# A change to a kernel

A Trainium2 kernel in Tile. Each change is traced through the code before it is run; then its result is given, and at the end why.

## The inputs

From the reference program:

~~~python
D_MODEL = 1024
BATCH = 1
SEQ = 2048
DEPTH = 2
DEC_BATCH = 1
DEC_SEQ = 64
PAST_LEN = 256
CHUNK = 64
HEAD_DIM = 64
N_HEADS_A = 16
N_KV_A = 2
WINDOW_A = 128
PAST_CHUNKS_A = WINDOW_A // CHUNK
N_HEADS_B = 16
PAST_CHUNKS_B = 8
REL_CLIP_B = 128
T5_BUCKETS = 32
T5_MAX_DIST = 128
WIDTH_A = N_HEADS_A * HEAD_DIM
WIDTH_B = N_HEADS_B * HEAD_DIM
IN_A = 2 * WIDTH_A + 2 * N_KV_A * HEAD_DIM
IN_B = 2 * WIDTH_B + 2 * N_HEADS_B * HEAD_DIM
EPS = 1e-6
NEG_INF = -1e30
kernel_name = 'hybrid_streaming_swa_sink_chunkband_step'
_drawn_inputs = setup_inputs
def setup_inputs(seed: int = 0) -> dict:
    key = jax.random.key(seed)
    ks = jax.random.split(key, 20)
    f32 = jnp.float32
    la = min(WINDOW_A, PAST_LEN)
    lb = min(PAST_CHUNKS_B * CHUNK, PAST_LEN)
    nrm = lambda k, shape, s=1.0: (jax.random.normal(k, shape, f32) * s).astype(f32)
    return {
        'x_prompt': nrm(ks[0], (BATCH, SEQ, D_MODEL)),
        'x_sample': nrm(ks[1], (DEC_BATCH, DEC_SEQ, D_MODEL)),
        'cache_k_a': nrm(ks[2], (DEC_BATCH, la, N_KV_A, HEAD_DIM)),
        'cache_v_a': nrm(ks[3], (DEC_BATCH, la, N_KV_A, HEAD_DIM)),
        'cache_k_b': nrm(ks[4], (DEC_BATCH, lb, N_HEADS_B, HEAD_DIM)),
        'cache_v_b': nrm(ks[5], (DEC_BATCH, lb, N_HEADS_B, HEAD_DIM)),
        't5_table': nrm(ks[6], (T5_BUCKETS, N_HEADS_A), 0.3),
        'norm_a': 1.0 + nrm(ks[7], (D_MODEL,), 0.02),
        'w_in_a': nrm(ks[8], (D_MODEL, IN_A), D_MODEL ** -0.5),
        'q_norm_a': 1.0 + nrm(ks[9], (HEAD_DIM,), 0.02),
        'k_norm_a': 1.0 + nrm(ks[10], (HEAD_DIM,), 0.02),
        'sinks_a': nrm(ks[11], (N_HEADS_A,), 0.5),
        'w_out_a': nrm(ks[12], (WIDTH_A, D_MODEL), WIDTH_A ** -0.5),
        'norm_b': 1.0 + nrm(ks[13], (D_MODEL,), 0.02),
        'w_in_b': nrm(ks[14], (D_MODEL, IN_B), D_MODEL ** -0.5),
        'q_norm_b': 1.0 + nrm(ks[15], (HEAD_DIM,), 0.02),
        'k_norm_b': 1.0 + nrm(ks[16], (HEAD_DIM,), 0.02),
        'rel_bias_b': nrm(ks[17], (N_HEADS_B, 2 * REL_CLIP_B + 1), 0.3),
        'w_out_b': nrm(ks[18], (WIDTH_B, D_MODEL), WIDTH_B ** -0.5),
    }
def setup_inputs(seed=0):
    import zlib
    import numpy as np
    out = dict(_drawn_inputs(seed))
    spreads = {}
    factors = {'t5_table': 2.804,
     'norm_a': 2.834,
     'q_norm_a': 8.0,
     'sinks_a': 64.0,
     'norm_b': 2.726,
     'q_norm_b': 8.0,
     'rel_bias_b': 4.377}
    for name, (base, spread) in spreads.items():
        noise = np.random.default_rng([zlib.crc32(name.encode()), seed]).standard_normal(out[name].shape)
        drawn = base * np.exp(spread * noise) if base else spread * noise
        out[name] = __import__('jax').numpy.asarray(drawn.astype(out[name].dtype))
    for name, factor in factors.items():
        out[name] = (out[name] * factor).astype(out[name].dtype)
    return out
~~~

## The kernel

This version passes the check below. Parts that the changes do not touch are left out, as marked.

~~~python
import math
from contextlib import ExitStack
import concourse.bass as bass
import concourse.tile as tile
from concourse import mybir
from concourse.masks import make_identity
# ... lines 7 to 12 stand in the diff
P = 128
D = 1024
KC = 8
SEQ = 2048
TS = 64
TOK = SEQ + TS
UT = 256
NU = SEQ // UT
NT = SEQ // P
NO = 8
OT = TOK // NO
HD = 64
CA = 128
CB = 256
EPS = 1e-6
BIG = 1e30
VL = 383
WB = 3
XB = 4
# ... lines 32 to 38 stand in the diff
FR = 0.6
KEEP = [1, 1] + [0] * (NU - 1)
PACE_B = 2.45
# ... lines 42 to 47 stand in the diff
    tc: tile.TileContext,
    x0: bass.AP,
    x0_rows: bass.AP,
    w_kv_a: bass.AP,
    w_qg_a: bass.AP,
    w_o_a: bass.AP,
    w_in_b: bass.AP,
    w_o_b: bass.AP,
# ... lines 56 to 77 left out
):
    nc = tc.nc
    cp = ctx.enter_context(tc.tile_pool(name="cp", bufs=1))
    sb = ctx.enter_context(tc.tile_pool(name="sb", bufs=2))
    pp = ctx.enter_context(tc.tile_pool(name="pp", bufs=2, space=bass.MemoryType.PSUM))
    dr = ctx.enter_context(tc.tile_pool(name="dr", bufs=1, space=bass.MemoryType.DRAM))
    uid = [0]
    def const(shape, name, dt=F32):
        return cp.tile(shape, dt, tag=name, name=name)
    def t(tag, shape, bufs=2, dt=F32):
        uid[0] += 1
        return sb.tile(shape, dt, tag=tag, name=f"{tag}_{uid[0]}", bufs=bufs)
    def psum(tag, cols, bufs, pool=None):
        uid[0] += 1
        return (pool or pp).tile([P, cols], F32, tag=tag, name=f"{tag}_{uid[0]}", bufs=bufs)
    scores_pool = [None]
    psum_a = psum_b = lambda tag, cols, bufs: psum(tag, cols, bufs, scores_pool[0])
    load = nc.sync.dma_start
    store = nc.sync.dma_start
    ident = const([P, P], "ident")
    make_identity(nc, ident)
    ones = const([P, 2], "ones")
# ... lines 100 to 102 left out
    gain = const([P, 2, KC], "gain")
# ... lines 104 to 108 left out
    sink = const([P, 16], "sink")
    nsink = const([P, 16], "nsink")
    tab = const([P, 16], "tab")
    held = {}
    def constants():
        load(qkg, qk_gain)
        load(sink, sinks.partition_broadcast(P))
        load(tab[:32], t5_table)
        held["oh"] = oh = t("row", [P, VL], 2)
        load(oh[:32, :VL], t5_onehot)
        load(kgr, k_gain_row.partition_broadcast(P))
        nc.vector.tensor_scalar(qsc, qkg[:, 0:2], -1.0, 1.0, op0=ALU.mult, op1=ALU.mult)
# ... lines 121 to 126 stand in the diff
        tc.add_manual_dep(
            x, anchor.name,
            mybir.DependencyInfo(mybir.DependencyClass.NoSync, mybir.DependencyReason.DATA),
            reason="order",
        )
    def bias_vectors_a():
        oh = held["oh"]
        ps = psum("tp", 512, 1)
        nc.tensor.matmul(ps[:16, :VL], tab[:32, :16], oh[:32, :VL], start=True, stop=True)
        held["va"] = va = t("row", [P, VL], 2)
        nc.vector.tensor_scalar(va[:16, :VL], ps[:16, :VL], -1.0, 1.0, op0=ALU.mult, op1=ALU.mult)
# ... lines 138 to 147 left out
    def spread(layer, q):
        for h in range(4 * q, 4 * q + 4):
            row = t("row", [P, VL], 2)
# ... lines 151 to 156 left out
    def bias_tile(layer, head):
# ... lines 158 to 165 left out
        src = skew[layer, head, 0, 127:128]
        load(near, bass.AP(tensor=src.tensor, offset=src.offset, ap=[[VL - 1, P], [1, 256]]))
# ... lines 168 to 171 left out
    def spread_first():
        for h in (0, 2):
            row = t("ph", [P, 5, 256], 2, F32R).bitcast(F32).rearrange("p a b -> p (a b)")
            row = row[:, : 2 * VL].rearrange("p (h v) -> p h v", v=VL)
            src = vec[0, h]
# ... lines 177 to 180 left out
        src = skew[0, 0, 0, 127:128]
        load(b, bass.AP(tensor=src.tensor, offset=src.offset, ap=[[VL - 1, P], [P * VL, 4], [1, 256]]))
# ... lines 183 to 185 left out
    def copy_caches(i):
        dst, src, n = (
            (ka_s, ck_a_rows[0], 64), (va_s, ck_a_rows[1], 64),
            (kb_s, ck_b_rows[0], 192), (vb_s, ck_b_rows[1], 192),
        )[i]
        behind(store(dst[0:n, :], src[64 : 64 + n, :]).ins, held["last"])
    units = [(u, UT, [(2 * u, 0, P), (2 * u + 1, P, P)]) for u in range(NU)]
    units.append((NU, TS, [(NT, 0, TS)]))
# ... lines 194 to 200 stand in the diff
        def __init__(self):
            self.queue, self.anchors, self.cost, self.lazy = [], {}, 0.0, False
        def put(self, cost, fn, urgent=False, lazy=False, weights=False):
            it = Item()
            it.fn, it.cost, it.urgent, it.weights = fn, cost, urgent, weights
            if urgent:
                self.queue.insert(sum(q.urgent for q in self.queue), it)
            else:
                self.queue.append(it)
# ... lines 210 to 213 left out
        def anchor(self, *instructions):
            for r in instructions:
                self.anchors[r.ins.engine] = r.ins
# ... lines 217 to 233 left out
        def drain(self, budget, most=KC):
            for it in list(self.queue):
                if budget <= 0:
                    break
                if it.fn is None or it.weights and most == 0:
                    continue
                most -= it.weights
                budget -= it.cost
                self.run(it)
        def share(self, least, parts, few):
# ... lines 244 to 250 stand in the diff
            for c in range(KC // J):
                chunks.append((src[c // 2, :, J * (c % 2) : J * (c % 2 + 1), :], C, J, J * c))
        spare = 3 if len(specs) > 1 else 0
        def fetch():
            c = len(raws)
            if c < len(chunks):
                src, C, J, _ = chunks[c]
                if spare and c % 2 and c > WB:
                    raw = t("p", [P, 640], 3)[:, :512]
                else:
                    raw = t("wraw", [P, 512], WB)
                rv = raw.rearrange("p (k c) -> p k c", k=J)
                held["w"] = load(rv, src).ins
                raws.append(rv)
        def split(i, w):
# ... lines 266 to 284 stand in the diff
            return fn
        ws, todo = [], []
        for i, (_, C, J, k0) in enumerate(chunks):
            if k0 == 0:
                ws.append([])
            w = Item()
            todo.append((i, w))
            for j in range(J):
                ws[-1].append((w, j))
        def emit(m=len(chunks)):
            while len(raws) < min(WB + spare, len(chunks)):
                fetch()
            for _ in range(min(m, len(todo))):
                i, w = todo.pop(0)
                w.item = bg.put(0.66, split(i, w), lazy=filler.n > 0, weights=True)
        return ws, fetch, emit
    def weights_of(w, k):
        wt, j = w[k]
        bg.run(wt.item)
        return wt.h[:, j, :], wt.l[:, j, :]
    def parts_of(xx, T, joint):
        if joint:
# ... lines 307 to 313 stand in the diff
        def kept(c):
# ... lines 315 to 322 stand in the diff
            c = len(raws)
            if c < 4:
                raw = t("xraw", [P, 2 * OT], XB)
                rv = raw[:, : 2 * T].rearrange("p (k s) -> p k s", k=2)
                held["last"] = load(rv, src[:, 2 * c : 2 * c + 2, o : o + T]).ins
                raws.append(rv)
        def split(c):
            def fn():
# ... lines 331 to 344 stand in the diff
                        behind(cast.ins, held["first"])
                    if c == 3:
# ... lines 347 to 353 stand in the diff
        def square(c):
            def fn():
                s2 = t("res", [P, 2 * OT], 2)[:, : 2 * T].rearrange("p (k s) -> p k s", k=2)
                sq = nc.scalar.activation(s2, raws[c], AF.Square)
                if lead is not None and c > 0:
                    behind(sq.ins, held["wh"])
                held["square"] = sq.ins
                part = t("o1" if x.sum else "G", [P, 256])
                nc.vector.tensor_tensor(part[:, :T], s2[:, 0], s2[:, 1], op=ALU.add)
                if x.sum:
                    nc.vector.tensor_tensor(x.sum[0][:, :T], x.sum[0][:, :T], part[:, :T], op=ALU.add)
# ... lines 365 to 368 left out
        for _ in range(XB):
# ... lines 370 to 377 left out
    rr = [const([P, NT + 1], f"rms{l}") for l in range(2)]
    def token_scales(unit, x, ps):
# ... lines 380 to 383 left out
        _, T, tiles = unit
        sums_to_scales(0, tiles[0][0], [part[:, i * P : (i + 1) * P] for i in range(len(tiles))], ps)
    def sums_to_scales(layer, tt, parts, ps):
        w = len(parts)
        for i, part in enumerate(parts):
            nc.tensor.matmul(ps[:, 2 * i : 2 * i + 2], part, ones, start=True, stop=True)
        v = t("ms", [P, 8])
        nc.vector.tensor_scalar(
            v[:, : 2 * w], ps[:, : 2 * w], 1.0 / D, EPS, op0=ALU.mult, op1=ALU.add
        )
        nc.gpsimd.tensor_tensor(
            rr[layer][:, tt : tt + w],
            v[:, : 2 * w].rearrange("p (i e) -> p i e", e=2)[:, :, 0],
# ... lines 397 to 402 stand in the diff
        tt = tiles[0][0]
        acc = t("ms", [P, 8])
        for i, (_, t0, n) in enumerate(tiles):
            r0 = (tt + i) * P
            for h in range(2):
                raw = t("xraw", [P, 2 * OT], XB)
                for d in range(0, P, n):
                    load(raw[d : d + n, 0:512], x0_rows[r0 : r0 + n, 512 * h : 512 * h + 512])
                s2 = t("res", [P, 2 * OT], 2)
                nc.scalar.activation(
                    s2[:, 0:512], raw[:, 0:512], AF.Square, accum_out=acc[:, 2 * i + h : 2 * i + h + 1],
# ... lines 414 to 419 left out
    def project(tile_, xc, w, C, res, ps=None):
        tt, t0, n = tile_
        ps = ps or psum("pj", 512, 2)
        for k in range(KC):
            wh, wl = weights_of(w, k)
            xh, xl = xc.parts[k // 2]
# ... lines 426 to 432 left out
            else:
                xh, xl = (a[:, k % 2, t0 : t0 + n] for a in (xh, xl))
# ... lines 435 to 442 left out
    def evacuate(layer, tt, n, ps, C, G, b=None):
        a = t("pa", [P, 384], 4)
        pieces = [(a[:, : C - G], ps[:, : C - G])]
        if G:
            out = a
            if b is None:
                b = t("pb", [P, 256], 5)
                out = a, b
            pieces.append((b[:, :G], ps[:, C - G : C]))
        else:
            out = a
        sc = rr[layer][:, tt : tt + 1]
        for dst, src in pieces:
            if n == P:
                held["evac"] = nc.scalar.activation(dst, src, AF.Identity, scale=sc).ins
            else:
                nc.scalar.activation(dst[:n], src[n:], AF.Identity, scale=sc[n:])
        if n < P:
            for dst, src in pieces:
                nc.vector.scalar_tensor_tensor(
# ... lines 463 to 468 stand in the diff
        pieces = [
# ... lines 470 to 476 stand in the diff
            for d, c in pieces:
                w = d.shape[1]
                nc.vector.scalar_tensor_tensor(
                    d, ps[lo, c : c + w], sc[lo], low[:, c : c + w], op0=ALU.mult, op1=ALU.add
                )
            split_v(TS, a[lo, 256:384], VS[:, 2])
        return a, bg.put(1.6, sums, True)
    def head_norm(n, src):
        H = src.shape[1] // HD
        f = []
        def squares():
# ... lines 488 to 490 left out
            for h in range(H):
                c = slice(h * HD, (h + 1) * HD)
                nc.vector.tensor_tensor_reduce(
                    out=sq[:n, c], in0=src[:, c], in1=src[:, c], op0=ALU.mult, op1=ALU.add,
                    scale=1.0, scalar=HD * EPS, accum_out=fv[:, h : h + 1],
                )
            nc.gpsimd.tensor_tensor(fv, fv, mhalf[:n, :H], op=ALU.pow)
        def scale():
# ... lines 499 to 502 left out
    def gate(n, g):
        def fn():
# ... lines 505 to 507 left out
            nc.vector.scalar_tensor_tensor(g, e[:n, :W], 1.0, g, op0=ALU.add, op1=ALU.mult)
        return [bg.put(0.3, fn)]
    def split_v(n, src, vt):
        sv = src.rearrange("p (h d) -> p h d", d=HD)
        nc.scalar.copy(vt[:n, :, 0:HD], sv)
        nc.gpsimd.tensor_tensor(vt[:n, :, HD:P], sv, vt[:n, :, 0:HD].bitcast(F32), op=ALU.subtract)
    def store_kv(layer, rows, kn, v, kdst, vdst):
        def fn():
            ko = t("ko", [P, 2 * HD], 1)
            nc.gpsimd.tensor_tensor(ko[rows], kn, kgr[rows, layer, :], op=ALU.mult)
            store(kdst, ko[rows])
            store(vdst, v)
# ... lines 520 to 537 stand in the diff
        st = t("res", [P, 2 * OT], 2)
        raw, r2, rv = st[:, 0:256], st[:, 128:256], st[:, 256:512]
        load(raw[:, :C], ktsrc)
        if both:
            split_to(KSA[0:64, 0:C], KSA[64:128, 0:C], raw[0:64, :C])
            split_to(KSB[64:128, 0:C], KSB[0:64, 0:C], raw[64:128, :C])
        else:
            load(r2[0:64, :C], ktsrc[64:128, :])
            split_to(KSA[0:64, 0:C], KSA[64:128, 0:C], raw[0:64, :C])
            split_to(KSB[0:64, 0:C], KSB[64:128, 0:C], r2[0:64, :C])
        rvv = rv[:, : C].rearrange("p (c h d) -> p c h d", h=2, d=HD)
# ... lines 549 to 552 left out
    def transpose(out, in_):
        n = in_.shape[0]
        nc.tensor.transpose(out, in_, ident[:n, :n])
# ... lines 556 to 568 left out
    class Filler:
# ... lines 570 to 572 left out
        def add(self, prefetch, weights, gen, early=True):
# ... lines 574 to 576 left out
        def step(self):
# ... lines 578 to 601 left out
            if not self.attending:
                bg.drain(FR * c)
# ... lines 604 to 609 left out
    def layer_a():
        items = []
        st = Item()
        st.w, st.x, st.bias, st.emit = {}, {}, {}, {}
        def add_unit(qd, place, unit):
            u, T, tiles = unit
            mine = []
# ... lines 617 to 621 left out
            def prefetch():
                lead = None
                if qd == 0 and u == 0:
                    (st.wkv, st.w[0]), lead, st.emit[0] = load_weights(0, (w_kv_a, 256), (w_qg_a[0], 512))
                cache = None if qd < KEEP[u] else xs[0]
# ... lines 627 to 641 left out
            def take_kv(it, ps):
                tt, t0, n = it.tile
                last = u == NU
# ... lines 645 to 652 left out
            def take_qg(it, ps):
                tt, t0, n = it.tile
# ... lines 655 to 686 left out
            def gen():
# ... lines 688 to 695 left out
                for it in mine:
                    if qd == 0 and not heads_up:
                        out = []
                        c = yield from project(it.tile, xc, st.wkv, 256, out)
                        if u == 1 and it is mine[0]:
                            token_scales(unit, xc, psum("o", 512, 1))
                        take_kv(it, out[0])
                        if u == 1:
                            row_scales(order[it.tile[0]])
                        yield c
# ... lines 706 to 711 stand in the diff
                        if qd == 2 and place == 0:
                            bias_vectors_b()
                            keep(1)
                        if qd == 2 and 1 <= place <= 4:
                            spread(1, place - 1)
                        if qd == 3 and 1 <= place <= 4:
                            copy_caches(place - 1)
                    yield c
            for it in mine:
                filler.total += 8 * (2 if it.tile[2] < P else 3) * (512 if qd else 768) / 2400
# ... lines 722 to 727 left out
        for qd in range(4):
            for place, unit in enumerate(order[2:5] + order[:2] + order[5:] if qd == 1 else order):
                add_unit(qd, place, unit)
        def keys(it):
            for q in it.knorm:
                bg.run(q)
            tt, t0, n = it.tile
            tp = psum_a("sa", 512, 4)[:, :n]
# ... lines 736 to 748 left out
        def turned(it, done):
            tp = psum("tp", 512, 1)
# ... lines 751 to 766 left out
        def queries(it, tp):
# ... lines 768 to 772 left out
            src = [tp[r].rearrange("p (j s) -> p j s", j=2) for r in halves]
# ... lines 774 to 777 left out
        def lows(it):
            d1, d2, src = it.low
# ... lines 780 to 789 left out
        def scores(it):
            for q in it.todo:
                bg.run(q)
            qd = it.qd
            u = it.unit[0]
            tt, t0, n = it.tile
# ... lines 796 to 801 left out
            K = (KA, KB)[kv]
            if u == NU:
                K = (KSA, KSB)[kv]
                k0, nk, b0 = 0, CA + TS, 0
                it.vts = [(VS[:, 0, kv], P), (VS[:TS, 1, kv], TS)]
            elif tt == 0:
                k0, nk, b0 = 0, P, P
                it.vts = [(VT[:, 0, kv], P)]
            else:
                k0, nk, b0 = (tt - 1) * P, 2 * P, 0
# ... lines 812 to 814 left out
            for h in range(4):
                if h % 2 == 0:
                    S = psum_a("sa", 512, 4)
# ... lines 818 to 823 left out
            for j in range(2):
# ... lines 825 to 834 left out
                for h in (2 * j, 2 * j + 1):
                    ex = nc.scalar.activation(
                        pv[:n, h % 2, : nk + 1], pv[:n, h % 2, : nk + 1], AF.Exp,
                        scale=-1.0, bias=nm[:n, h : h + 1], accum_out=sm[:n, h : h + 1],
# ... lines 839 to 848 left out
        def values(it):
            qd = it.qd
            tt, t0, n = it.tile
            ph = t("ph", [P, 5, 256], 2, F32R)
            pl = t("pl", [P, 5, 256], 2, F32R)
            hi, lo = [], []
            for c, (vt, kn) in enumerate(it.vts):
                PT = psum_a("sa", 512, 4)
# ... lines 857 to 862 left out
        def outputs(it):
            qd = it.qd
            tt, t0, n = it.tile
            hi, lo = it.hi, it.lo
# ... lines 867 to 879 left out
        def pipeline():
            N = len(items)
            for i in range(-3, N + 1):
# ... lines 883 to 893 left out
                if 0 <= i - 1:
                    values(items[i - 1])
                    bg.share(AL, AP_, 3)
                if 0 <= i + 2 < N and items[i + 2].qd == 0:
                    filler.to(c0 + 0.6 * (end - c0))
                    keys(items[i + 2])
                filler.to(c0 + 0.8 * (end - c0))
                turned(items[i + 2] if 0 <= i + 2 < N else None, items[i - 1] if 0 <= i - 1 else None)
                filler.to(c0 + 0.95 * (end - c0))
                if 0 <= i - 1:
                    outputs(items[i - 1])
# ... lines 905 to 915 stand in the diff
        o1 = t("o1", [P, 256])
        o1v = o1[:, : J * n].rearrange("p (j s) -> p j s", j=J)
        for hh, rows in enumerate(halves):
            nc.scalar.copy(o1v[rows], Ov[64:128, :, hh, :])
        for hh, rows in enumerate(halves):
            nc.vector.tensor_tensor(o1v[rows], Ov[0:64, :, hh, :], o1v[rows], op=ALU.add)
        nc.gpsimd.tensor_tensor(o1v, gtv, o1v, op=ALU.mult)
        store(dst, o1v)
    def layer_b():
        its = []
        st = Item()
        st.w, st.x, st.bias, st.emit = {}, {}, {}, {}
        def add_unit(hp, unit):
            u, T, tiles = unit
            it = Item()
            it.hp, it.unit, it.ready = hp, unit, False
            its.append(it)
            last = u == NU
            cols = slice(2 * hp * HD, (2 * hp + 2) * HD)
# ... lines 935 to 950 stand in the diff
                    if last:
                        pr, sums = evacuate_sample(tt, out[0], it.gate[:, e])
                        it.prs.append(pr)
                        v, kn = pr[:n, 256:384], pr[n:, 0:128]
                        it.todo += [sums] + head_norm(P, pr[:, 0:128]) + gate(P, it.gate[:, e, 0:HD])
                        it.todo.append(
                            store_kv(1, slice(n, P), kn, v, kb_s[192:256, cols], vb_s[192:256, cols])
                        )
# ... lines 959 to 968 stand in the diff
                    if tt >= NT - 4:
                        o = (tt - (NT - 4)) * P
                        it.todo.append(
                            store_kv(1, slice(0, P), kn, v, kb_p[o : o + P, cols], vb_p[o : o + P, cols])
                        )
                    it.ready = e == len(tiles) - 1
                    yield c
            filler.total += 8 * (6 if T == UT else 2) * 512 / 2400
            it.mark = filler.total
            filler.add(prefetch, weights if u == 0 else None, gen)
        for hp in range(8):
            for unit in order:
                add_unit(hp, unit)
        def queries(it):
            for q in it.todo:
                bg.run(q)
            u, T, tiles = it.unit
# ... lines 986 to 988 left out
            tp = psum("tp", 512, 1)
# ... lines 990 to 1002 left out
            kt = [tp[r, T : 2 * T] for r in halves]
# ... lines 1004 to 1024 left out
        def scores(it, i, h):
            u, T, tiles = it.unit
            hp = it.hp
            if hp not in st.bias:
                st.bias[hp] = [bias_tile(1, 2 * hp + e) for e in range(2)]
            tt, t0, n = tiles[i]
# ... lines 1031 to 1037 left out
            S = psum_b("sb", 1024, 2)
# ... lines 1039 to 1047 left out
            else:
                kt0 = max(tt - 4, 0)
                K, k0, nk, w = (KA, KB)[h], kt0 * P, (tt - kt0 + 1) * P, 4
                near, b0 = max(nk - 256, 0), 640 - nk
                o = 512 - near
                for c0, c1 in ((0, near), (near, nk)):
# ... lines 1054 to 1056 left out
                    dst = S[:n, o + c0 : o + c1]
# ... lines 1058 to 1065 left out
            ex = nc.scalar.activation(
                p[:n, :nk], p[:n, :nk], AF.Exp,
                scale=-1.0, bias=it.nm[:n, c : c + 1], accum_out=it.sm[:n, c : c + 1],
            )
            bg.anchor(mi, ex)
            if c == w - 1:
                nc.vector.reciprocal(it.sm[:n, :w], it.sm[:n, :w])
                it.G = G = t("G", [P, 256])
                if u == NU:
                    nc.gpsimd.tensor_tensor(
                        G[:, 0:HD], it.gate[:, 0, 0:HD], it.sm[:, 0:1].to_broadcast([P, HD]), op=ALU.mult
                    )
                    return
                for e in range(len(tiles)):
                    nc.gpsimd.tensor_tensor(
                        G[:n, e * P : (e + 1) * P].rearrange("p (h d) -> p h d", d=HD),
                        it.gate[:n, e].rearrange("p (h d) -> p h d", d=HD),
                        it.sm[:n, 2 * e : 2 * e + 2].unsqueeze(2).to_broadcast([n, 2, HD]),
                        op=ALU.mult,
                    )
        def values(it, i, h, short):
# ... lines 1087 to 1094 stand in the diff
                kt0 = max(tt - 4, 0)
                m, kb = tt - kt0 + 1, kt0 - it.base
            PT = psum_b("sb", 1024, 2)
            PTv = PT.rearrange("p (c x) -> p c x", x=P)
            for c in range(m):
                transpose(PTv[:, (kb + c) % 5, :n], it.p[i, h][:n, c * P : (c + 1) * P])
                if short:
# ... lines 1102 to 1108 stand in the diff
            if i == len(it.unit[2]) - 1:
                return [products(it, h)]
            return []
        def sample_outputs(it):
            O = psum("o", 512, 1)
            for c in range(3):
                vs = VS[:, c].rearrange("p h d -> p (h d)")
                nc.tensor.matmul(O[:, 0:256], it.ph[0][:, c, 0:P], vs, start=c == 0, stop=False)
                nc.tensor.matmul(O[:, 0:256], it.pl[0][:, c, 0:P], vs, start=False, stop=c == 2)
            it.o = o = t("o1", [P, 256])[:, 0:HD]
            for hh, r in enumerate(halves):
                nc.scalar.copy(o[r], O[r, hh * P : hh * P + HD])
            for hh, r in enumerate(halves):
                nc.vector.tensor_tensor(o[r], O[r, hh * P + HD : (hh + 1) * P], o[r], op=ALU.add)
            nc.gpsimd.tensor_tensor(o, it.G[:, 0:HD], o, op=ALU.mult)
        def sample_turned(it):
            tp = psum("o", 512, 1)
            transpose(tp[0:HD, 0:P], it.o)
            o = t("o1", [P, 256])[:, 0:TS]
            for hh, r in enumerate(halves):
                nc.scalar.activation(o[r], tp[0:HD, hh * TS : (hh + 1) * TS], AF.Identity, scale=0.5)
            store(og[1][:, it.hp, SEQ:TOK], o)
            finished[1, NU] = finished.get((1, NU), 0) + 1
# ... lines 1132 to 1141 stand in the diff
                nc.tensor.matmul(it.O[:, h * T + q0 : h * T + q1_], vt, p[:, c, q0:q1_], start=start, stop=stop)
# ... lines 1143 to 1149 stand in the diff
                    n = tiles[0][2]
# ... lines 1151 to 1158 stand in the diff
                if h == 1:
                    finish_pairs(
                        it.O[:, : 2 * T].rearrange("p (j e s) -> p j e s", j=1, e=2),
                        gt,
                        T,
                        og[1][:, it.hp : it.hp + 1, u * UT : u * UT + T],
# ... lines 1165 to 1167 left out
            for x in short:
                between += [lambda x=x, low=low: product(x, low) for low in range(2) if (x, low) != (short[0], 0)]
            return between, rest
        def pipeline():
# ... lines 1172 to 1180 left out
            for x, it in enumerate(its):
# ... lines 1182 to 1192 left out
                for y, (i, h) in enumerate(heads):
# ... lines 1194 to 1196 left out
                    short, nxt = todo.pop(0) if todo else ([], None)
# ... lines 1198 to 1214 left out
            while todo:
                filler.to(filler.done + 2.6)
                short, nxt = todo.pop(0)
# ... lines 1218 to 1230 left out
    def sum_squares(first, o, rv):
# ... lines 1232 to 1234 left out
        for a, b in zip(ends, ends[1:]):
            dst, x = sums(a, b), s2[:, :, a - o : b - o]
# ... lines 1237 to 1239 left out
    def block_scales(o):
        tiles = [tt for tt in range(NT) if o < (tt + 1) * P <= o + OT]
        if o + OT == TOK:
            nc.vector.tensor_copy(sums(TOK, TOK + TS), sums(SEQ, TOK))
            tiles.append(NT)
        sums_to_scales(1, tiles[0], [sums(tt * P, (tt + 1) * P) for tt in tiles], psum("o", 512, 1))
    def output_jobs(layer, half, xin, xout):
        st = Item()
        st.x, st.emit, st.res = {}, None, None
        def residual(j, c):
            rv = t("res", [P, 2 * OT], 2).rearrange("p (k s) -> p k s", k=2)
            load(rv, xin[:, c : c + 2, j * OT : (j + 1) * OT])
# ... lines 1252 to 1258 stand in the diff
            def prefetch():
# ... lines 1260 to 1266 stand in the diff
            def gen():
                oc = st.x.pop(j)
                w = st.w
                for m in range(4):
                    if m % 2 == 0:
                        c = 4 * half + m
                        rv, st.res = st.res or residual(j, c), None
                    ps = psum("pj", 512, 2)
                    for k in range(KC):
                        oh, ol = (a[:, k % 2, :] for a in oc.parts[k // 2])
                        wh, wl = (a[:, m * P : (m + 1) * P] for a in weights_of(w, k))
                        nc.tensor.matmul(ps[:, :OT], wh, oh, start=k == 0, stop=False)
                        nc.tensor.matmul(ps[:, :OT], wh, ol, start=False, stop=False)
# ... lines 1280 to 1286 stand in the diff
                            sum_squares(half == 0 and m == 1, o, rv)
                            if half and m == 1 and j:
                                block_scales(o - OT)
                    if m == 3:
                        key = ("x1", "y")[layer], j
                        finished[key] = finished.get(key, 0) + 1
                    yield 3 * OT / 2400
            filler.total += 96 * OT / 2400
            filler.add(prefetch, weights if j == 0 else None, gen)
        for j in range(NO):
            add_unit(j)
    with tc.manual_schedule(engines={mybir.EngineType.PE}):
        attend_a = layer_a()
        for half in range(2):
            output_jobs(0, half, x0, x1)
        attend_b = layer_b()
        for half in range(2):
            output_jobs(1, half, x1, y)
        with tc.tile_pool(name="pa", bufs=4, space=bass.MemoryType.PSUM) as scores_pool[0]:
            attend_a()
        with tc.tile_pool(name="pb", bufs=2, space=bass.MemoryType.PSUM) as scores_pool[0]:
# ... lines 1308 to 1331 left out
def kernel(**inputs):
# ... lines 1333 to 1344 left out
    ins = {}
# ... lines 1346 to 1373 left out
    ins["qk_gain"] = np.stack(
        [np.concatenate([a[n], a[n]]) for n in ("q_norm_a", "q_norm_b", "k_norm_a", "k_norm_b")],
        axis=1,
# ... lines 1377 to 1396 left out
    for name, arr in ins.items():
        arr = np.ascontiguousarray(arr)
        arrays[f"in_{name}_dram"] = arr
        args.append(
            nc.dram_tensor(f"in_{name}_dram", arr.shape, _mybir.dt.from_np(arr.dtype), kind="ExternalInput").ap()
        )
    for i, shape in enumerate(_OUTS):
        args.append(nc.dram_tensor(f"out_{i}_dram", shape, _mybir.dt.float32, kind="ExternalOutput").ap())
# ... lines 1405 to 1412 left out
~~~

## The check

Each version is built for the chip and then run in the instruction-level simulator with its race detector on. The run must end, and the outputs must be finite and agree with the reference within bounds. A version can fail by a data race, a semaphore race, a deadlock, NaN or inf, wrong values, a read of memory that it has not written, or a refusal by the build. The simulator fills memory that was never written with NaN and refuses most reads of bytes that still belong to an earlier tile. Tile gives a tile its slot at its first write; tiles of one tag take their slots in the order in which the code first writes them, while other ready work may be reordered; a deadlock over slots is found when the kernel is built.

## Change 1, to the kernel above

~~~diff
--- before.py
+++ after.py
@@ -7,6 +7,8 @@
 from concourse._compat import with_exitstack
 F32 = mybir.dt.float32
 F32R = mybir.dt.float32r
+F16 = mybir.dt.float16
+I32 = mybir.dt.int32
 AF = mybir.ActivationFunctionType
 ALU = mybir.AluOpType
 AX = mybir.AxisListType
@@ -32,7 +34,7 @@
 XN = 7
 EARLY = 3
 MORE = 4.7
-WN = 13
+WN = 12
 AVG_A = 5.02
 AL, AP_ = 0.7, 4
 BL, BP_ = 1.8, 4
@@ -42,6 +44,7 @@
 PACE_S = 2.9
 QY = 1
 NS = 4
+HB, WB_, PB, VB = 2.0 ** 10, 2.0 ** 14, 2.0 ** 14, 16.0
 @with_exitstack
 def hybrid_encoder_kernel(
     ctx: ExitStack,
@@ -121,6 +124,72 @@
         nc.vector.tensor_scalar(ksc, qkg[:, 2:4], HD ** 0.5, 1.0, op0=ALU.mult, op1=ALU.mult)
         nc.vector.tensor_scalar(nsink, sink, -1.0, 1.0, op0=ALU.mult, op1=ALU.mult)
         nc.vector.tensor_scalar(kgr, kgr, HD ** 0.5, 1.0, op0=ALU.mult, op1=ALU.mult)
+    NSCAN = 84
+    most = const([P, NSCAN], "most")
+    scl = const([P, 8], "scl")
+    S_W, C_B, G_B, S_WO, S_OG, C_O = (scl[:, i : i + 1] for i in range(6))
+    gsb = const([P, KC], "gsb")
+    scans = []
+    def scan_source(i):
+        if i < 64:
+            return w_in_b[i // 8, i % 8 // 2, :, i % 2, :]
+        if i < 80:
+            return w_o_b[(i - 64) // 8, i % 8 // 2, :, i % 2, :]
+        return cv_b[2 * (i - 80) : 2 * (i - 80) + 2].rearrange("e p c h d -> p e (c h d)")
+    def scan(n):
+        for _ in range(n):
+            i = len(scans)
+            if i == NSCAN:
+                return
+            raw = t("scan", [P, 512], 2)
+            dst = raw if i < 80 else raw.rearrange("p (e c) -> p e c", e=2)
+            behind(load(dst, scan_source(i)).ins, held["last"])
+            scans.append(raw)
+            nc.vector.tensor_reduce(
+                most[:, i : i + 1], raw, axis=AX.X, op=ALU.max, apply_absolute_value=True
+            )
+    def scales():
+        assert len(scans) == NSCAN
+        mv = most[:, 0:64].rearrange("p (h k) -> p h k", k=KC)
+        nc.vector.tensor_tensor(
+            mv, mv, gain[:, 1, :].unsqueeze(1).to_broadcast([P, KC, KC]), op=ALU.mult
+        )
+        top = const([P, 4], "top")
+        for j, (a, b) in enumerate(((0, 64), (64, 80), (80, 84))):
+            nc.vector.tensor_reduce(
+                top[:, j : j + 1], most[:, a:b], axis=AX.X, op=ALU.max, apply_absolute_value=True
+            )
+        ps = psum("tp", 512, 1)
+        for j in range(3):
+            nc.tensor.transpose(ps[0:1, j * P : (j + 1) * P], top[:, j : j + 1], ident)
+        row = const([P, 16], "scrow")[0:1]
+        m, e, r, o = row[:, 0:3], row[:, 3:6], row[:, 6:9], row[:, 10:16]
+        def times(dst, a, c):
+            nc.vector.tensor_scalar(dst, a, c, 1.0, op0=ALU.mult, op1=ALU.mult)
+        nc.vector.tensor_reduce(
+            m, ps[0:1, 0 : 3 * P].rearrange("p (j q) -> p j q", j=3), axis=AX.X, op=ALU.max
+        )
+        nc.vector.tensor_scalar(m, m, 1e-12, 1.0, op0=ALU.max, op1=ALU.mult)
+        nc.vector.scalar_tensor_tensor(
+            m[:, 2:3], m[:, 0:1], float(D), m[:, 2:3], op0=ALU.mult, op1=ALU.max
+        )
+        nc.vector.tensor_scalar(e.bitcast(I32), m.bitcast(I32), 0x7F800000, None, op0=ALU.bitwise_and)
+        nc.vector.reciprocal(r, e)
+        times(o[:, 0:1], r[:, 0:1], WB_)
+        times(o[:, 1:2], e[:, 0:1], 1 / (HB * WB_))
+        times(o[:, 2:3], e[:, 0:1], 0.5 / (VB * PB))
+        times(o[:, 3:4], r[:, 1:2], WB_)
+        nc.vector.scalar_tensor_tensor(
+            o[:, 4:5], r[:, 2:3], 8.0, r[:, 0:1], op0=ALU.mult, op1=ALU.mult
+        )
+        nc.vector.scalar_tensor_tensor(
+            o[:, 5:6], e[:, 2:3], 1 / (8.0 * WB_), e[:, 0:1], op0=ALU.mult, op1=ALU.mult
+        )
+        nc.vector.tensor_tensor(o[:, 5:6], o[:, 5:6], e[:, 1:2], op=ALU.mult)
+        ps = psum("tp", 512, 1)
+        nc.tensor.matmul(ps[:, 0:6], ones[0:1, 0:1].to_broadcast([1, P]), o, start=True, stop=True)
+        nc.vector.tensor_copy(scl[:, 0:6], ps[:, 0:6])
+        nc.vector.tensor_scalar(gsb, gain[:, 1, :], S_W, 1.0, op0=ALU.mult, op1=ALU.mult)
     vec = dr.tile([2, 16, VL], F32, tag="vec", name="vec")
     skew = dr.tile([2, 16, P, VL], F32, tag="skew", name="skew")
     def behind(x, anchor):
@@ -194,7 +263,9 @@
     order = units[:-2] + [units[-1], units[-2]]
     og = [dr.tile([P, KC, TOK], F32, tag=n, name=n) for n in ("oga", "ogb")]
     x1 = dr.tile([P, KC, TOK], F32, tag="x1", name="x1")
-    xs = [dr.tile([P, 2 * KC * TOK], F32, tag=n, name=n) for n in ("xsa", "xsb")]
+    xs = [dr.tile([P, 2 * KC * TOK], dt, tag=n, name=n) for n, dt in (("xsa", F32), ("xsb", F16))]
+    def wide(x):
+        return x if x.dtype == F16 else x.bitcast(F32)
     class Item:
         pass
     class Background:
@@ -244,7 +315,8 @@
             left = sum(it.weights for it in self.queue)
             self.drain(max(least, self.cost / parts), 1 if left <= few else 2)
     bg = Background()
-    def load_weights(g, *specs):
+    def load_weights(g, *specs, scale=None):
+        dt = F32R if scale is None else F16
         chunks, raws = [], []
         for src, C in specs:
             J = 512 // C
@@ -266,19 +338,22 @@
             def fn():
                 _, C, J, k0 = chunks[i]
                 rv = raws[i]
-                w.h = wh = t("wh", [P, J, C], WN, F32R)
-                w.l = wl = t("wl", [P, J, C], WN, F32R)
-                if g is None:
+                w.h = wh = t("wh", [P, J, C], WN, dt)
+                w.l = wl = t("wl", [P, J, C], WN, dt)
+                if g is None and scale is not None:
+                    nc.scalar.activation(wh, rv, AF.Identity, scale=scale)
+                    nc.vector.scalar_tensor_tensor(wl, rv, scale, wh, op0=ALU.mult, op1=ALU.subtract)
+                elif g is None:
                     nc.scalar.copy(wh, rv)
                     nc.vector.tensor_tensor(wl, rv, wh.bitcast(F32), op=ALU.subtract)
                 else:
                     for j in range(J):
-                        s = gain[:, g, k0 + j : k0 + j + 1]
+                        s = (gain[:, 0], scale)[g][:, k0 + j : k0 + j + 1]
                         r = nc.scalar.activation(wh[:, j, :], rv[:, j, :], AF.Identity, scale=s)
                         if C == 256:
                             held["wh"] = r.ins
                         nc.vector.scalar_tensor_tensor(
-                            wl[:, j, :], rv[:, j, :], s, wh[:, j, :].bitcast(F32),
+                            wl[:, j, :], rv[:, j, :], s, wide(wh[:, j, :]),
                             op0=ALU.mult, op1=ALU.subtract,
                         )
                 fetch()
@@ -307,7 +382,10 @@
             return xx[:, : 4 * T].rearrange("p (k s) -> p k s", k=2), None
         v = xx[:, : 4 * T].rearrange("p (e k s) -> p e k s", e=2, k=2)
         return v[:, 0], v[:, 1]
-    def load_act(src, o, T, squares=False, joint=False, lead=None, cache=None, cached=False):
+    def load_act(
+        src, o, T, squares=False, joint=False, lead=None, cache=None, cached=False, dt=F32R,
+        rows=None, scale=None,
+    ):
         x = Item()
         x.parts, x.items, x.squares, x.sum = [], [], [], []
         raws = []
@@ -315,8 +393,8 @@
             return cache[:, o * 2 * KC + 4 * c * T : o * 2 * KC + 4 * (c + 1) * T]
         if cached:
             for c in range(4):
-                xx = t("xx", [P, 4 * OT], XN, F32R)
-                held["last"] = load(xx[:, : 4 * T].bitcast(F32), kept(c)).ins
+                xx = t("xx", [P, 4 * OT], XN, dt)
+                held["last"] = load(wide(xx[:, : 4 * T]), kept(c)).ins
                 x.parts.append(parts_of(xx, T, joint))
             return x
         def fetch():
@@ -331,14 +409,19 @@
                 if len(raws) <= c:
                     bg.run(x.squares[c - XB])
                 rv = raws[c]
-                xx = t("xx", [P, 4 * OT], XN, F32R)
+                xx = t("xx", [P, 4 * OT], XN, dt)
                 xh, xl = parts = parts_of(xx, T, joint)
-                if joint:
-                    cast = nc.scalar.copy(xh[:, :, :T], rv)
-                    nc.gpsimd.tensor_tensor(xh[:, :, T:], rv, xh[:, :, :T].bitcast(F32), op=ALU.subtract)
+                hi, lo = (xh[:, :, :T], xh[:, :, T:]) if joint else (xh, xl)
+                if scale is not None:
+                    cast = nc.scalar.activation(hi, rv, AF.Identity, scale=scale)
+                    nc.vector.scalar_tensor_tensor(lo, rv, scale, hi, op0=ALU.mult, op1=ALU.subtract)
                 else:
-                    cast = nc.scalar.copy(xh, rv)
-                    nc.gpsimd.tensor_tensor(xl, rv, xh.bitcast(F32), op=ALU.subtract)
+                    if rows is not None:
+                        (nc.vector, nc.gpsimd)[c % 2].tensor_tensor(
+                            rv, rv, rows[:, :T].unsqueeze(1).to_broadcast([P, 2, T]), op=ALU.mult
+                        )
+                    cast = nc.scalar.copy(hi, rv)
+                    nc.gpsimd.tensor_tensor(lo, rv, wide(hi), op=ALU.subtract)
                 if not squares and "first" in held:
                     behind(cast.ins, held["square"])
                     if c:
@@ -347,7 +430,7 @@
                         held.pop("first")
                 x.parts.append(parts)
                 if cache is not None:
-                    store(kept(c), xx[:, : 4 * T].bitcast(F32))
+                    store(kept(c), wide(xx[:, : 4 * T]))
                 if not squares:
                     fetch()
             return fn
@@ -397,6 +480,17 @@
             mhalf[:, :w],
             op=ALU.pow,
         )
+    def token_rows(unit):
+        _, T, tiles = unit
+        ps = psum("tp", 512, 1)
+        for i, (tt, _, _) in enumerate(tiles):
+            nc.tensor.matmul(
+                ps[:, i * P : (i + 1) * P], rr[1][:, tt : tt + 1].to_broadcast([P, P]), ident,
+                start=True, stop=True,
+            )
+        rows = t("rows", [P, UT], 1)
+        nc.vector.tensor_scalar(rows[:, :T], ps[:, :T], HB, 1.0, op0=ALU.mult, op1=ALU.mult)
+        return rows
     def row_scales(unit):
         _, T, tiles = unit
         w = len(tiles)
@@ -463,6 +557,19 @@
                     dst[:n], src[:n], sc[:n], dst[:n], op0=ALU.mult, op1=ALU.add
                 )
         return out
+    def evacuate_b(tt, ps, g):
+        a = t("pa", [P, 384], 4)
+        true = a if tt >= NT - 4 else a[:, 0:256]
+        nc.scalar.activation(true, ps[:, : true.shape[1]], AF.Identity, scale=C_B)
+        c = VB / (HB * WB_)
+        v = ps[:, 256:384].rearrange("p (h d) -> p h d", d=HD)
+        vh = held["VH"][:, tt]
+        nc.scalar.activation(vh[:, :, 0:HD], v, AF.Identity, scale=c)
+        nc.vector.scalar_tensor_tensor(
+            vh[:, :, HD:P], v, c, vh[:, :, 0:HD], op0=ALU.mult, op1=ALU.subtract
+        )
+        held["evac"] = nc.scalar.activation(g, ps[:, 384:512], AF.Identity, scale=C_B).ins
+        return a
     def evacuate_sample(tt, ps, g):
         a = t("pa", [P, 384], 4)
         lo, hi = halves
@@ -470,7 +577,7 @@
             (a[lo, 0:128], 0), (a[hi, 0:128], 128), (a[lo, 256:384], 256),
             (g[lo, 0:HD], 384), (g[hi, 0:HD], 384 + HD),
         ]
-        sc = rr[1][:, tt : tt + 1]
+        sc = C_B
         low = t("res", [P, 2 * OT], 2)[lo, 0:512]
         nc.scalar.activation(low, ps[hi], AF.Identity, scale=sc[hi])
         def sums():
@@ -520,18 +627,18 @@
         return bg.put(0.1, fn)
     KA = const([P, SEQ], "KA", F32R)
     KB = const([P, SEQ], "KB", F32R)
-    VT = const([P, NT, 2, P], "VT", F32R)
+    VT = t("values", [P, NT, 2, P], 1, F32R)
     KSA = const([P, CB + TS], "KSA", F32R)
     KSB = const([P, CB + TS], "KSB", F32R)
     VS = const([P, 3, 2, P], "VS", F32R)
     def split_to(dst_hi, dst_lo, src, scale=None):
         if scale is None:
             a = nc.scalar.copy(dst_hi, src)
-            b = nc.vector.tensor_tensor(dst_lo, src, dst_hi.bitcast(F32), op=ALU.subtract)
+            b = nc.vector.tensor_tensor(dst_lo, src, wide(dst_hi), op=ALU.subtract)
         else:
             a = nc.scalar.activation(dst_hi, src, AF.Identity, scale=scale)
             b = nc.vector.scalar_tensor_tensor(
-                dst_lo, src, scale, dst_hi.bitcast(F32), op0=ALU.mult, op1=ALU.subtract
+                dst_lo, src, scale, wide(dst_hi), op0=ALU.mult, op1=ALU.subtract
             )
         return a, b
     def load_cache(ktsrc, vsrc, C, both):
@@ -706,6 +813,8 @@
                     out = []
                     c = yield from project(it.tile, xc, st.w[qd], 512, out)
                     take_qg(it, out[0])
+                    if qd:
+                        scan(1 if it is mine[-1] or qd == 3 else 0)
                     if it is mine[-1]:
                         if qd == 0 and 1 <= place <= 3:
                             spread(0, place)
@@ -905,11 +1014,11 @@
                 filler.to(end)
                 assert i + 3 >= N or items[i + 3].ready
         return pipeline
-    def gate_t(GT, n):
+    def gate_t(GT, n, scale=0.5):
         J = GT.shape[1]
         gt = t("gt", [P, 256], 1)
         gtv = gt[:, : J * n].rearrange("p (j s) -> p j s", j=J)
-        nc.scalar.activation(gtv, GT, AF.Identity, scale=0.5)
+        nc.scalar.activation(gtv, GT, AF.Identity, scale=scale)
         return gtv
     def finish_pairs(Ov, gtv, n, dst):
         J = gtv.shape[1]
@@ -935,16 +1044,21 @@
             def prefetch():
                 for j in range(NO):
                     assert finished["x1", j] == 2 or j * OT >= u * UT + T
-                st.x[hp, u] = x = load_act(x1, u * UT, T, False, T == TS, None, xs[1], hp > 0)
+                rows = None if hp else token_rows(unit)
+                st.x[hp, u] = x = load_act(
+                    x1, u * UT, T, False, T == TS, None, xs[1], hp > 0, F16, rows
+                )
                 return x
             def weights(*m):
                 if hp not in st.emit:
-                    (st.w[hp],), _, st.emit[hp] = load_weights(1, (w_in_b[hp], 512))
+                    (st.w[hp],), _, st.emit[hp] = load_weights(1, (w_in_b[hp], 512), scale=gsb)
                 st.emit[hp](*m)
             def gen():
                 xc = st.x.pop((hp, u))
                 it.prs, it.todo = [], []
                 it.gate = t("pb", [P, 2, P], 5)
+                if "VH" not in held:
+                    held["VH"] = t("values", [P, NT, 2, P], 1, F16)
                 for e, (tt, t0, n) in enumerate(tiles):
                     out = []
                     c = yield from project((tt, t0, n), xc, st.w[hp], 512, out)
@@ -959,10 +1073,9 @@
                         it.ready = True
                         yield c
                         continue
-                    pr = evacuate(1, tt, n, out[0], 512, P, it.gate[:, e])
+                    pr = evacuate_b(tt, out[0], it.gate[:, e])
                     it.prs.append(pr)
                     v, kn = pr[:n, 256:384], pr[:n, 128:256]
-                    split_v(n, v, VT[:, tt])
                     it.todo += head_norm(n, pr[:n, 0:256]) + gate(n, it.gate[:n, e])
                     if it is its[0] and e == 0:
                         block_scales(TOK - OT)
@@ -1087,8 +1200,9 @@
             u, T, tiles = it.unit
             tt, t0, n = tiles[i]
             if i == 0:
-                it.ph[h] = t("ph", [P, 5, 256], 2, F32R)
-                it.pl[h] = t("pl", [P, 5, 256], 2, F32R)
+                it.ph[h], it.pl[h] = (
+                    t(x, [P, 5, 256], 2, F32R if u == NU else F16) for x in ("ph", "pl")
+                )
             if u == NU:
                 n, m, kb = P, 3, 0
             else:
@@ -1102,7 +1216,10 @@
                     short.pop(0)()
             while short:
                 short.pop(0)()
-            bg.anchor(*split_to(it.ph[h][:, :m, t0 : t0 + n], it.pl[h][:, :m, t0 : t0 + n], PTv[:, :m, :n]))
+            bg.anchor(*split_to(
+                it.ph[h][:, :m, t0 : t0 + n], it.pl[h][:, :m, t0 : t0 + n], PTv[:, :m, :n],
+                None if u == NU else PB,
+            ))
         def then(it, i, h):
             if it.unit[0] == NU:
                 return [([], lambda: sample_outputs(it)), ([], lambda: sample_turned(it))]
@@ -1132,10 +1249,11 @@
         def products(it, h):
             u, T, tiles = it.unit
             ta, tb = tiles[0][0], tiles[1][0]
-            wide = [(VT[:, kt, h], kt - it.base, 0, UT) for kt in range(max(tb - 4, 0), ta + 1)]
-            short = [(VT[:, ta - 4, h], ta - 4 - it.base, 0, P)] if ta >= 4 else []
-            short.append((VT[:, tb, h], (tb - it.base) % 5, P, UT))
-            last = len(wide) - 1
+            VH = held["VH"]
+            full = [(VH[:, kt, h], kt - it.base, 0, UT) for kt in range(max(tb - 4, 0), ta + 1)]
+            short = [(VH[:, ta - 4, h], ta - 4 - it.base, 0, P)] if ta >= 4 else []
+            short.append((VH[:, tb, h], (tb - it.base) % 5, P, UT))
+            last = len(full) - 1
             def product(x, low, start=False, stop=False):
                 vt, c, q0, q1_ = x
                 p = (it.ph, it.pl)[low][h]
@@ -1143,7 +1261,7 @@
             def begin():
                 if h == 0:
                     it.O = psum("o", 512, 1)
-                product(wide[0], 0, start=True)
+                product(full[0], 0, start=True)
                 product(short[0], 0)
             def rest():
                 if h == 1:
@@ -1151,8 +1269,8 @@
                     GT = psum("tp", 512, 1)
                     for e, (_, t0, _) in enumerate(tiles):
                         transpose(GT[:, t0 : t0 + n], it.G[:n, e * P : (e + 1) * P])
-                    gt = gate_t(GT[:, :T].rearrange("p (j s) -> p j s", j=1), T)
-                for y, x in enumerate(wide):
+                    gt = gate_t(GT[:, :T].rearrange("p (j s) -> p j s", j=1), T, G_B)
+                for y, x in enumerate(full):
                     if y:
                         product(x, 0)
                     product(x, 1, stop=y == last)
@@ -1252,7 +1370,9 @@
             return rv
         def weights(*m):
             if st.emit is None:
-                (st.w,), _, st.emit = load_weights(None, ((w_o_a, w_o_b)[layer][half], 512))
+                (st.w,), _, st.emit = load_weights(
+                    None, ((w_o_a, w_o_b)[layer][half], 512), scale=(None, S_WO)[layer]
+                )
             st.emit(*m)
         def add_unit(j):
             o = j * OT
@@ -1260,7 +1380,7 @@
                 for u, T, tiles in units:
                     if u * UT < o + OT and u * UT + T > o:
                         assert finished[layer, u] == (4 * len(tiles), 8)[layer]
-                st.x[j] = x = load_act(og[layer], o, OT)
+                st.x[j] = x = load_act(og[layer], o, OT, dt=(F32R, F16)[layer], scale=(None, S_OG)[layer])
                 if half == 0 and j == 0:
                     st.res = residual(0, 0)
                 return x
@@ -1280,7 +1400,16 @@
                         nc.tensor.matmul(ps[:, :OT], wl, oh, start=False, stop=k == KC - 1)
                         if k < KC - 1:
                             yield 3 * OT / 2400
-                    nc.vector.tensor_tensor(rv[:, m % 2], ps[:, :OT], rv[:, m % 2], op=ALU.add)
+                    if layer:
+                        nc.vector.scalar_tensor_tensor(
+                            rv[:, m % 2], ps[:, :OT], C_O, rv[:, m % 2], op0=ALU.mult, op1=ALU.add
+                        )
+                    else:
+                        nc.vector.tensor_tensor(rv[:, m % 2], ps[:, :OT], rv[:, m % 2], op=ALU.add)
+                        if (half, j, m) == (1, 3, 0):
+                            scales()
+                        else:
+                            scan(1 + (m == 0))
                     if m % 2:
                         store(xout[:, c : c + 2, o : o + OT], rv)
                         if layer == 0:
~~~

### Trace

1. Diff in order.
- New dtypes. `WN` 13→12 (tags `wh`, `wl`). Constants HB, WB_, PB, VB.
- `scan`/`scales`: tag `scan` (2×2 KiB), consts `most`, `scl`, `gsb`, `top`, `scrow`; PSUM tag `tp`, twice.
- `xsb` becomes F16; `wide()` is added. `load_weights` and `load_act` gain `scale`, `dt`, `rows`.
- `token_rows`: `tp`, tag `rows` (1 buf). `evacuate_b` writes `VH`; `evacuate_sample` uses `C_B`.
- `VT` moves to tag `values`, 1 buf; `VH` shares it.
- `scan` calls in layer A and the output jobs; `gate_t` scale; F16 `ph`/`pl`; `wide` is renamed `full` in `products`; output layer 1 uses F16 and `C_O`.

2. Does `assert len(scans) == NSCAN` hold? In layer A only `if qd:` scans. For qd 1 and 2, `it is mine[-1]` gives one per unit, 9 each. For qd 3, every item: 8·2+1 = 17. The total is 35. Output jobs add `1 + (m == 0)`, 5 per j: half 0 gives 40 (75); half 1 gives j=0 80, and j=1 m=0,1,2 gives 82, 83, 84. Later calls hit `if i == NSCAN: return`. `scales()` fires at (1,3,0), after 84.

3. Scan indices. i=0 gives hp 0, c 0; i=63 gives hp 7, `[3,:,1,:]`; i=64 gives `w_o_b[0]`; i=79 gives `[1,3,:,1]`; i=83 gives `cv_b[6:8]`. The slices match the chunk formula for C=512, J=1. Column i%8 is the chunk k, so `(h k)` pairs with `gain[:,1,k]`. The gain may be signed, and the second reduction takes absolute values.

4. `scales` on the engines. The transposes write [1,128] rows at 0, 128 and 256 of one bank, and nothing accumulates there. The reduction reads one PSUM tensor. The bit mask runs on int32 views; the Trainium skill's raw-bit mode passes an immediate as a raw 32-bit pattern, so `e` is the power of two at or below `m`. The broadcast matmul has K=1, `ones` stationary with step 0, and 6 columns; each column of `scl` has the same value in all partitions. The names `S_W`…`C_O` follow o[0..5] in order.

5. Do the scales cancel? The projection holds x·HB · w·WB_/e0, and `C_B` = e0/(HB·WB_) restores it. V is kept as v·VB/e0 through `c = VB/(HB*WB_)`. P is scaled by PB, and `G_B` = 0.5·e0/(VB·PB) restores both with the old 0.5. Output: og·8/(e2·e0) times w·WB_/e1; `C_O` = e2·e0·e1/(8·WB_). All cancel.

6. Can fp16 overflow? A normalized row has entries at most 32, times 1024 = 32768. Weights: below 2·2^14 = 32768. V: at most 32·32·2e0 before scaling, ·16/e0 = 32768. P is at most about 2^14. og: 2·e2 times a gate of at most 2048·e0, ·8/(e2·e0) = 32768. All stay under 65504. The low parts retain residuals; with m0 near 0.45, e2·e0 is near 64 and og sits near 0.1, so an absolute step of 2^-24 leaves roughly 2^-21 relative precision. No visible loss.

7. Dtype pairing in matmuls. Layer B projection: both sides F16. `products`: `VH` F16 with F16 `ph`/`pl`. Sample: `ph` F32R if `u == NU`, with F32R `VS`, unscaled (`None if u == NU`), gate 0.5 unchanged. Output layer 1: `dt=(F32R, F16)[layer]` and weights with `scale` both F16. Cache: `xsb` F16, stored and loaded through `wide`, which leaves F16 alone. No mixture remains in the printed lines.

8. Who writes rr[1] before `token_rows`? Block j's scales are emitted at half 1, j+1, m=1. Unit 0 needs tiles 0, 1 (block 0, emitted at j=1); unit 6 needs tiles 12, 13 (block 6: 1584 < 1664, 1792 ≤ 1848, emitted at j=7). Block 7 (tiles 14, 15, NT) is emitted in `its[0]`, e=0; its users are the sample and unit 7, seventh and eighth after unit 0 in `order`. The prefetch distance is left out; only a look-ahead of about seven units would break this.
The matmul gives sum_k rr[k]·ident[k,n] = rr[n] in every partition, and the multiply applies it once, while evacuation no longer uses rr. No double scaling.

9. `rows` has one slot. Could the next write hang? Its readers are the in-place multiplies on `rv`, which need only raw loads and `rows`, not the next `rows`. Raw slots come free by casts of the preceding unit, whose `xx` slots need earlier PE work. A later `rows` write holding `tp` therefore has no printed route back to those multiplies.

10. `values` shared by VT (16 KiB) and VH (8 KiB). VH is first written in layer B's first `gen`. Its input asserts `finished["x1", j] == 2`, and half 1 comes behind all half 0 jobs, which assert `finished[layer, u] == 4·len(tiles)` for every u. So every attention A read of VT is written earlier, and VT can be released. `held["VH"]` is set before `evacuate_b`. Each hp rewrites VH[:, tt] with tracked dependencies.

11. `WN` 12. qd 0 holds 4 chunks (256 columns, J=2) plus 8 = 12, exactly the slots. The next group waits for a release, as all but one chunk did with 13; those releases are qd 0 matmuls, which need nothing from the next group.

12. Is `gsb` written before the hp 0 weights read it? `scales()` is emitted at j=3 of half 1; the split is queued when the filler emits layer B's weights, in left-out lines, and runs no earlier. Of 12 slots half 1 holds 8, so four could be early. `EARLY = 3` fits an emission near j=5, but the line is not printed. Open, no fault shown.

13. Does `scales` on PE wait on itself through `held["last"]`? The last scan is emitted at j=1, m=2, ordered behind an activation load for a unit close ahead. PE has already consumed j=3's activations up to m=0, so a load for j=2 or 3 must be complete. No cycle.

14. `evacuate_b`: `v` in `pr[:,256:384]` is read only for `tt >= NT - 4`, exactly where `true` is 384 wide. GpSimd's new operands are all SBUF; PSUM reads are on ScalarE and VectorE; the F16 writes go to SBUF.

15. Space: minus 2·2 KiB for `wh`/`wl`, plus 4 KiB `scan`, 1 KiB `rows`, and under 0.6 KiB of consts, so about +1.5 KiB. The total cannot be formed.

16. Weighing: arithmetic, dtypes and orders close. The riskiest new access is the layer B weight split reading `gsb`; `scales()` at (1, 3, 0) precedes it if emission keeps near `EARLY = 3`. A pass is expected, with that emission and space as the remaining risks.

Verdict before the run: it passes the check (chance of passing: 73 in 100).

### Result

The version passed the check. It also gave the right result on a Trainium2 chip.

## Why change 1 passed

A near version deadlocked:

~~~text
DeadlockException: Deadlock detected!
Tile wraw_2694_13168 (needed by I-13169, InstDMACopy from kernel.py::335) is waiting for a slot of tag 'wraw' of pool 'sb' (bufs=3); all of that tag's slots are held by wraw_2680_13108, wraw_2681_13110, wraw_2682_13112.
Tile xraw_2584_12620 (needed by I-12621, InstDMACopy from kernel.py::405) is waiting for a slot of tag 'xraw' of pool 'sb' (bufs=4); all of that tag's slots are held by xraw_2538_12397, xraw_2539_12399, xraw_2540_12401, xraw_2541_12403.
Tile o_2536_12392 (needed by I-12393, InstMatmult from kernel.py::487) is waiting for a slot of tag 'o' of pool 'pp' (bufs=1); all of that tag's slots are held by o_2527_12353.
[cut]
~~~

From that version to this one:

~~~diff
--- before.py
+++ after.py
@@ -483,5 +483,5 @@
     def token_rows(unit):
         _, T, tiles = unit
-        ps = psum("o", 512, 1)
+        ps = psum("tp", 512, 1)
         for i, (tt, _, _) in enumerate(tiles):
             nc.tensor.matmul(
~~~

The riskiest place is `token_rows`, whose PE matmul needs a PSUM slot while filler work sits between attention steps. PE order is fixed by `tc.manual_schedule(engines={mybir.EngineType.PE})`. `ps = psum("tp", 512, 1)` keeps it safe: where printed, a `tp` tile's PE writes finish inside one routine and what remains is evacuation, as with `GT` and `gate_t`.

The near version used `psum("o", 512, 1)`. Its message shows o_2536_12392, needed by an InstMatmult, waiting for the only `o` slot, held by o_2527_12353. The message does not name that tile's writer. Likely it is an attention output: in layer B, `it.O` opens in `begin` at `h == 0`, takes further `product` matmuls, and closes only after `finish_pairs` at `h == 1`. The waiting matmul then stands in PE order ahead of the matmuls that would let the slot go.

The remaining waits follow: without `rows`, the multiplies on `rv` cannot run, so xraw_2538_12397 to xraw_2541_12403, numbered right after it, stay held. The `wraw` wait is likely further back-pressure.

The deciding rule comes from the code and the message: one slot, PE in written order. The near version yields no program for a chip. This version also gave the right result on the chip.

The trace in hindsight. Step 9 came nearest: it finds "no printed route back" from a `rows` write holding `tp` to the multiplies. It does not ask whether another tile of that PSUM tag is still open across filler work, which is what broke the near version, so the pass was only partly explained. Step 16 ranked `gsb` riskiest instead. The recounts hold: 84 scans by half 1, j=1, m=2; fp16 bounds of 32768; 12 weight slots for 4 + 8 chunks.

The pass settles for this build the doubts left open: prefetch distance (step 8), emission of the weight split after `scales()` (step 12) and space (step 15). Steps 8, 12 and 13 rested on left-out emission lines; step 12's `EARLY = 3` and step 13's "a load for j=2 or 3" were guesses.

To carry over. When a change adds a matmul to filler work under a fixed PE order, check for its one-slot PSUM tag whether an earlier tile of that tag can still be waiting for matmuls written later.
